# Transformer block: retention mixer, pooled windows and top-4 expert feed-forward layer

A Trainium2 kernel in raw Bass, and a series of changes to it. Each change is traced through the code, then its result is given.

The kernel mixes 512 tokens first and then runs a gated expert layer in which each expert takes up to 88 tokens per block. Expert weights stream through `ring` in twelve chunks per expert, eight for gate and up and four for down; the scalar and vector engines split each chunk into a high and a low half for the tensor engine. Chunk `nth(s, c)` is counted in `slot_loaded`, `high_ready`, `low_ready` and `chunk_used`, and the expert steps are counted in semaphores such as `gu_taken`, `act32_ready` and `act_ready`. Pool adds finished expert rows into `acc` by an indirect accumulating DMA, except those of the last expert's first block, which go through `y_last` and a matmul. Experts with more than 88 tokens get further blocks in `further_blocks`, where every engine runs either `one` or `skip` for block n and the `more` semaphores keep the engines in step.

## The inputs

The reference program's inputs, by name, type and shape:

~~~text
x: float32 [1, 512, 1024]
norm_mix_w: float32 [1, 1024]
w_in: float32 [1, 1024, 2560]
ret_norm_w: float32 [1, 512]
w_pool: float32 [1, 4, 128, 128]
pool_scale: float32 [1, 512]
w_out: float32 [1, 1024, 1024]
norm_ffn_w: float32 [1, 1024]
w_router: float32 [1, 1024, 32]
b_router: float32 [1, 32]
w_gu: float32 [1, 32, 1024, 2048]
b_gu: float32 [1, 32, 2048]
w_down: float32 [1, 32, 1024, 1024]
b_down: float32 [1, 32, 1024]
norm_final_w: float32 [1024]
~~~

## The kernel

This version passes the check below. Parts that the changes do not touch are left out, as marked.

~~~python
from contextlib import ExitStack
import concourse.bass as bass
from concourse import mybir
ALU = mybir.AluOpType
ACT = mybir.ActivationFunctionType
AX_X = mybir.AxisListType.X
F32 = mybir.dt.float32
BF16 = mybir.dt.bfloat16
F16 = mybir.dt.float16
I32 = mybir.dt.int32
U32 = mybir.dt.uint32
P = 128
CAP = 88
EPS = 1e-6
TOP_K = 4
WINDOWS = (2, 4, 8, 16)
LIMIT = 7.0
ALPHA = 1.702
CHUNK = 64
SCALE_X = 16.0
SCALE_W = 32.0
SCALE_A = 64.0
SCALE_G = 1024.0
UNSCALE = 1.0 / (SCALE_X * SCALE_W)
def build_program(nc, x, norm_mix_w, w_in, ret_norm_w, w_pool, pool_scale, w_out, norm_ffn_w, w_router,
                  b_router, w_gu, b_gu, w_down, b_down, norm_final_w, rope, decay, small, out):
    _, S, D = x.shape
    E = w_router.shape[2]
    F = w_down.shape[2]
    NT = S // P
    KD = D // P
    W = w_in.shape[2] // 5
    H = W // P
    NF = 2 * F // P
    BLOCKS = -(-S // CAP)
    RANKS = BLOCKS * CAP
    DUMMY = S + RANKS
    GU_CH = KD
    DN_CH = F // P // 2
    CH = GU_CH + DN_CH
    RAW = CH // 2
    SLOT = 2 * F
    GB = 4
    PER = NF // GB
    assert D == F and W == 512 and H == 4 and NT == 4 and GU_CH == 8 and S == 512 and PER * CAP <= 512 and CAP <= P - E
    acc = nc.dram_tensor("acc", [DUMMY, D], F32, kind="Internal").ap()
    nothing = nc.dram_tensor("nothing", [1, P], F32, kind="Internal").ap()
    with ExitStack() as ctx:
        def sb(name, shape, dt=F32):
            return ctx.enter_context(nc.sbuf_tensor(name, shape, dt))
        def sem(name):
            return ctx.enter_context(nc.semaphore(name))
        ring = sb("ring", [P, CH, SLOT])
        arena = sb("arena", [P, 24160])
        at = [0]
        def region(cols):
            at[0] += cols
            return arena[:, at[0] - cols:at[0]]
# ... lines 59 to 75 left out
        PADS = 16
# ... lines 77 to 97 left out
        BD = P - E
# ... lines 99 to 102 left out
        fin_w = reg_r[:, 0:1024]
        sm = sb("sm", [P, small.shape[1]])
        ident = sm[:, 0:128]
        tri_f = sm[:, 128:256]
        iota32 = sm[:, 256:288]
        token = sm[:, 288:288 + NT]
        slot_base = sm[:, 292:292 + BLOCKS]
        corr = sm[:, 320:384].rearrange("p (g c) -> p g c", g=H)
        ranks = sm[:, 384:384 + RANKS]
        tri = sb("tri", [P, P], BF16)
        ones = sb("ones", [P, P], BF16)
        wp_sb = sb("wp_sb", [P, H, P])
        wr_sb = sb("wr_sb", [P, KD, E])
        br_sb = sb("br_sb", [P, E])
# ... lines 117 to 145 left out
        ps = ctx.enter_context(nc.psum_tensor("ps", [P, 8, 512], F32))
# ... lines 147 to 168 left out
        def bank(key):
            return ps[:, bank_of[key], :]
        def take(pe, key):
            if turn_of[key]:
                pe.wait_ge(bank_free[bank_of[key]], turn_of[key])
        def emptied(eng, key):
            eng.wait_ge(bank_free[bank_of[key]], turn_of[key] + 1)
        def free(ins, key):
            ins.then_inc(bank_free[bank_of[key]], 1)
# ... lines 178 to 248 left out
        sig_ready = sem("sig_ready")
        act_ready = sem("act_ready")
        yT_ready = sem("yT_ready")
        row_turned = sem("row_turned")
        row_ready = sem("row_ready")
        meta_made = sem("meta_made")
        meta_done = sem("meta_done")
        meta_ready = sem("meta_ready")
        slot_gate_ready = sem("slot_gate_ready")
        slot_placed = sem("slot_placed")
        slot_row_ready = sem("slot_row_ready")
        acc_stored = sem("acc_stored")
        acc_loaded = [sem(f"acc_loaded{t}") for t in range(NT)]
        scattered = sem("scattered")
        more = {k: sem(f"more_{k}") for k in ("high", "low", "used", "onehot", "gathered", "xT", "biased",
                                              "glu", "lin", "prod", "sig", "act32", "ah", "act", "yT", "turned",
                                              "row", "stored", "meta_done", "meta", "slot_gate", "slot_place", "slot_row")}
        more_loaded = [sem(f"more_loaded{s}") for s in range(RAW)]
        passed = sem("passed")
        tail_loaded = sem("tail_loaded")
        wg_turned = sem("wg_turned")
        wgT_ready = sem("wgT_ready")
        pad_cleared = sem("pad_cleared")
        bias_done = sem("bias_done")
        acc_ready = sem("acc_ready")
# ... lines 274 to 278 left out
        WIN_RAW = (0, 2, 4, 0, 2)
        WIN_SPLIT = (6, 8, 6, 8, 0)
        def win(c):
            return ring[:, WIN_RAW[c]:WIN_RAW[c] + 2, :].rearrange("p s c -> p (s c)")
        def win_split(c):
            return ring[:, WIN_SPLIT[c]:WIN_SPLIT[c] + 2, :].bitcast(F16)
        def win_half(a, half):
            return a[..., half * KD * W // 2:(half + 1) * KD * W // 2]
        def wout(k):
            j = (k + 4) % 8
            return ring[:, 4 + j // 2, (j % 2) * D:(j % 2 + 1) * D]
        def phase(c):
            return (c - DN_CH) % RAW
        def nth(s, c):
            return CH * s + c - DN_CH
        def load_gu(sp, k, e, slot):
            return sp.dma_start(ring[:, slot, :],
                                w_gu[0, bass.ds(e, 1), k * P:(k + 1) * P, :].rearrange("a p c -> (a p) c"))
        def load_dn(sp, j, e, slot):
            src = w_down[0, bass.ds(e, 1), 2 * j * P:2 * (j + 1) * P, :].rearrange("a (j p) c -> p (a j) c", p=P)
            return sp.dma_start(ring[:, slot, :].rearrange("p (j c) -> p j c", j=2), src)
        def split_of(slot):
            return ring[:, RAW + (slot + 2) % RAW, :].bitcast(F16).rearrange("p (i c) -> p i c", i=2)
        def act_high(act, slot):
            return act.activation(split_of(slot)[:, 0, :], ring[:, slot, :], ACT.Copy, scale=SCALE_W)
        def dve_low(dve, slot):
            return dve.scalar_tensor_tensor(split_of(slot)[:, 1, :], ring[:, slot, :], SCALE_W,
                                            split_of(slot)[:, 0, :], ALU.mult, ALU.subtract)
        MISC = ps[:, 6:8, :]
        GU = ps[:, 0:4, 0:PER * CAP]
        YT = ps[:, 4:6, 0:4 * CAP]
# ... lines 310 to 316 left out
        def product(pe, o, w, col, src, k, start, stop):
            for n, (i, j) in enumerate(((0, 0), (0, 1), (1, 0))):
                mm = pe.matmul(o, w[:, i, col:col + P], src[:, j, k, :], start=start and n == 0,
                               stop=stop and n == 2, skip_group_check=True)
            return mm
# ... lines 322 to 327 left out
        def gu_tile(b, j):
            return 2 * b + j if j < 2 else NF // 2 + 2 * b + j - 2
# ... lines 330 to 335 left out
        def pe_down(pe, slot, f):
            for d in range(KD):
                mm = product(pe, YT[:, d // 4, (d % 4) * CAP:(d % 4 + 1) * CAP], split_of(slot),
                             (f % 2) * D + d * P, actT, f, f == 0 and d % 4 == 0, f == KD - 1)
            return mm
        def pe_turn_rows(pe):
            for d in range(KD):
                mm = pe.transpose(MISC[0:CAP, d // 4, (d % 4) * P:(d % 4 + 1) * P], yT[:, d, :], ident)
            return mm
        def dve_onehot(dve, e, first_rank):
            return dve.tensor_tensor(
                onehot, ranks[:, bass.ds(first_rank, CAP)].unsqueeze(1).to_broadcast([P, NT, CAP]),
                rank1[:, bass.ds(e, 1), :].rearrange("p a t -> p (a t)").unsqueeze(2).to_broadcast([P, NT, CAP]),
                ALU.is_equal)
        def act_xT(act, q, i):
            src = (MISC if i == 0 else YT)[:, :, 0:4 * CAP]
            return act.activation(xT[:, q, i].rearrange("p (a k) c -> p a (k c)", a=2), src, ACT.Copy)
        def act_meta(act, e):
            return act.activation(slot_meta[0:CAP, bass.ds(e, 1), :].rearrange("p a c -> p (a c)"),
                                  MISC[0:CAP, 1, 4 * CAP:4 * CAP + 3], ACT.Copy)
        def pool_slot_gate(pool, e):
            return pool.tensor_tensor(slot_gate[0:CAP, bass.ds(e, 1)],
                                      slot_meta[0:CAP, bass.ds(e, 1), 0:1].rearrange("p a c -> p (a c)"),
                                      slot_meta[0:CAP, bass.ds(e, 1), 1:2].rearrange("p a c -> p (a c)"), ALU.add)
        def pool_slot_place(pool, e, b):
            return pool.tensor_tensor(slot_place[0:CAP, bass.ds(e, 1)],
                                      slot_meta[0:CAP, bass.ds(e, 1), 2:3].rearrange("p a c -> p (a c)"),
                                      slot_base[0:CAP, bass.ds(b, 1)], ALU.add)
        def pool_slot_row(pool, e):
            return pool.tensor_copy(slot_row[0:CAP, :], slot_place[0:CAP, bass.ds(e, 1)])
        def pool_scatter(pool):
            return pool.indirect_dma_start(out=acc, out_offset=bass.IndirectOffsetOnAxis(ap=slot_row[0:CAP, 0:1], axis=0),
                                           in_=y_row[0:CAP, :], in_offset=None, compute_op=ALU.add)
        def dve_bias(dve, e):
            return dve.scalar_tensor_tensor(
                gub.rearrange("p b h (j c) -> p b (h j) c", j=2), GU.rearrange("p b (j c) -> p b j c", j=PER), UNSCALE,
                bguT[:, bass.ds(e, 1), :].rearrange("p a (b j) -> p (a b) j", b=GB).unsqueeze(3)
                .to_broadcast([P, GB, PER, CAP]), ALU.mult, ALU.add)
        def dve_glu(dve):
            return dve.tensor_scalar(gub[:, :, 0], gub[:, :, 0], LIMIT, None, ALU.min)
        def dve_lin(dve):
            return dve.tensor_scalar(gub[:, :, 1], gub[:, :, 1], LIMIT, -LIMIT, ALU.min, ALU.max)
        def dve_prod(dve):
            return dve.scalar_tensor_tensor(gub[:, :, 1], gub[:, :, 1], 1.0, gub[:, :, 0], ALU.add, ALU.mult)
        def dve_act32(dve):
            return dve.scalar_tensor_tensor(gub[:, :, 1], gub[:, :, 1], SCALE_A, sig, ALU.mult, ALU.mult)
        def act_ah(act):
            return act.activation(actT[:, 0].rearrange("p (b j) c -> p b (j c)", b=GB), gub[:, :, 1], ACT.Copy)
        def dve_al(dve):
            return dve.tensor_tensor(actT[:, 1].rearrange("p (b j) c -> p b (j c)", b=GB), gub[:, :, 1],
                                     actT[:, 0].rearrange("p (b j) c -> p b (j c)", b=GB), ALU.subtract)
        def act_sig(act):
            return act.activation(sig, gub[:, :, 0], ACT.Sigmoid, scale=ALPHA)
        def act_yT(act, half):
            return act.activation(yT[:, 4 * half:4 * half + 4, :].rearrange("p k c -> p (k c)"),
                                  YT[:, half, :], ACT.Copy, scale=1.0 / (SCALE_A * SCALE_W * SCALE_G))
        def act_row(act, half, rows, scale):
            return act.activation(rows[0:CAP, half * 512:(half + 1) * 512], MISC[0:CAP, half, :], ACT.Copy, scale=scale)
        def further_blocks(eng, block, skip_block, setup=None):
            most = eng.value_load(count_max_i[0:1, 0:1], min_val=0, max_val=S)
            with eng.If(most > CAP):
                if setup:
                    setup()
                with eng.Fori(0, E) as e:
                    c = eng.value_load(count_i[0:1, bass.ds(e, 1)], min_val=0, max_val=S)
                    with eng.Fori(1, BLOCKS) as b:
                        with eng.If(c > b * CAP):
                            block(e, b, e * (BLOCKS - 1) + b)
                            eng.sem_inc(passed, 1)
                        with eng.Else():
                            skip_block(e * (BLOCKS - 1) + b)
                        eng.nop()
                    eng.nop()
                eng.nop()
            with eng.Else():
                eng.nop()
            eng.nop()
            return most
        block = ctx.enter_context(nc.Block())
        @block.sync
        def _(sp):
            def load_x(t):
                sp.dma_start(x_sb[:, t, :], xt_d[:, t, :]).then_inc(x_loaded[t], 16)
            def load_win0(half):
                src = w_in[0, half * D // 2:(half + 1) * D // 2, 0:W].rearrange("(k p) c -> p k c", p=P)
                dst = win_half(win(0), half).rearrange("p (k c) -> p k c", k=KD // 2)
                sp.dma_start(dst, src).then_inc(win_loaded[0] if half else win0_loaded, 16)
            load_x(0)
            load_win0(0)
# ... lines 425 to 443 left out
            def early(n):
                if n < GU_CH:
                    load_gu(sp, n, 0, n % RAW).then_inc(slot_loaded[n % RAW], 16)
                else:
                    load_gu(sp, n - GU_CH, 1, n % RAW).then_inc(slot_loaded[n % RAW], 16)
            def chunk(s, c):
                slot = phase(c)
                sp.wait_ge(low_ready, nth(s, c) - RAW + 1)
                ins = load_gu(sp, c, s, slot) if c < GU_CH else load_dn(sp, c - GU_CH, s - 1, slot)
                ins.then_inc(slot_loaded[slot], 16)
# ... lines 454 to 474 left out
            for t in range(NT):
                sp.wait_ge(x2_ready, t + 1)
                sp.dma_start(acc[t * P:(t + 1) * P, :], x_sb[:, t, :]).then_inc(acc_stored, 16)
            for c in range(DN_CH, CH):
                chunk(1, c)
# ... lines 480 to 482 left out
            for j in range(DN_CH):
                slot = phase(j)
                sp.wait_ge(low_ready, nth(E, j) - RAW + 1)
                load_dn(sp, j, E - 1, slot).then_inc(slot_loaded[slot], 16)
            sp.wait_ge(counts_ready, 1)
            sp.wait_ge(low_ready, CH * E)
            def one(e, b, n):
                for c in range(CH):
                    if c >= RAW:
                        sp.wait_ge(more["low"], CH * (n - 1) + c - RAW + 1)
                    ins = load_gu(sp, c, e, c % RAW) if c < GU_CH else load_dn(sp, c - GU_CH, e, c % RAW)
                    ins.then_inc(more_loaded[c % RAW], 16)
                sp.wait_ge(more["stored"], 16 * n)
            def skip(n):
                for s in range(RAW):
                    sp.sem_inc(more_loaded[s], 32)
            further_blocks(sp, one, skip)
            sp.wait_ge(scattered, 16 * (E - 1))
            for t in range(NT):
                sp.dma_start(x_sb[:, t, :], acc[t * P:(t + 1) * P, :]).then_inc(acc_loaded[t], 16)
            for t in range(NT):
                sp.wait_ge(out_ready, t + 1)
# ... lines 505 to 507 left out
        def _(pool):
# ... lines 509 to 519 left out
            for n, g in enumerate(reversed(range(H))):
# ... lines 521 to 525 left out
                while w < WINDOWS[g]:
                    dst = psum_a if src is not psum_a else psum_b
                    pool.tensor_tensor(dst[:, w:PADS + S], src[:, w:PADS + S], src[:, 0:PADS + S - w], ALU.add)\
                        .then_inc(pool_step, 1)
                    pool.memset(dst[:, 0:w], 0.0).then_inc(pool_step, 1)
                    step += 2
                    pool.wait_ge(pool_step, step)
                    src = dst
                    w *= 2
                pool.tensor_tensor(src[:, PADS:2 * PADS], src[:, PADS:2 * PADS], corr[:, g, :], ALU.mult)\
                    .then_inc(window_ready, 1)
            pool.wait_ge(small_loaded, 16)
            pool.wait_ge(acc_stored, 16 * NT)
            def add_rows(e):
                pool.wait_ge(meta_ready, e + 1)
                pool_slot_gate(pool, e).then_inc(slot_gate_ready, 1)
                pool_slot_place(pool, e, 0).then_inc(slot_placed, 1)
                pool.wait_ge(slot_placed, e + 1)
                if e:
                    pool.wait_ge(scattered, 16 * e)
                pool_slot_row(pool, e).then_inc(slot_row_ready, 1)
                pool.wait_ge(slot_row_ready, e + 1)
                pool.wait_ge(row_ready, 2 * e + 2)
                pool_scatter(pool).then_inc(scattered, 16)
# ... lines 550 to 552 left out
            def last_added():
                pool.wait_ge(scattered, 16 * (E - 1))
            def one(e, b, n):
                pool.wait_ge(more["meta"], n)
                pool_slot_gate(pool, E).then_inc(more["slot_gate"], 1)
                pool_slot_place(pool, E, b).then_inc(more["slot_place"], 1)
                pool.wait_ge(acc_stored, 16 * NT)
                pool.wait_ge(more["slot_place"], n)
                pool_slot_row(pool, E).then_inc(more["slot_row"], 1)
                pool.wait_ge(acc_stored, 16 * NT)
                pool.wait_ge(more["slot_row"], n)
                pool.wait_ge(more["row"], n)
                pool_scatter(pool).then_inc(more["stored"], 16)
                pool.wait_ge(more["stored"], 16 * n)
            def skip(n):
                pool.sem_inc(more["slot_gate"], 1)
                pool.sem_inc(more["slot_place"], 1)
                pool.sem_inc(more["slot_row"], 1)
                pool.dma_start(nothing, small[0:1, 0:P]).then_inc(more["stored"], 16)
                pool.wait_ge(more["stored"], 16 * n)
            further_blocks(pool, one, skip, last_added)
        @block.scalar
        def _(act):
            act.dma_start(nm_row, norm_mix_w[0:1, :].to_broadcast([P, D])).then_inc(nm_loaded, 16)
            act.dma_start(sm[:, :], small).then_inc(small_loaded, 16)
            act.dma_start(bgu_raw[:, :], b_gu[0].rearrange("e (q c) -> (e q) c", q=4)).then_inc(bgu_loaded, 16)
            with nc.allow_non_contiguous_dma(reason="512 weights, one on each partition and group"):
                act.dma_start(ps_w[:, :], pool_scale[0].rearrange("(g p) -> p g", p=P)).then_inc(norms_loaded, 16)
            act.wait_ge(eps_made, 1)
# ... lines 582 to 619 left out
            def high_win0(half):
                act.wait_ge(win_loaded[0] if half else win0_loaded, 16)
                act.activation(win_half(win_split(0)[:, 0], half), win_half(win(0), half), ACT.Copy,
                               scale=SCALE_W).then_inc(win_high, 1)
# ... lines 624 to 634 left out
            def qk(n):
                act.wait_ge(qk_turned, n + 1)
                dst = (qT if n < 4 else kT)[:, :, (n % 4) * P:(n % 4 + 1) * P]
                ins = act.activation(dst, bank(("qk", n)).rearrange("p (h c) -> p h c", h=H), ACT.Copy)
                free(ins, ("qk", n))
            def gate_sig(t):
                act.wait_ge(z_done, 8 + t + 1)
                act.activation(gate_sb[:, t, :], bank(("z", 8 + t)), ACT.Sigmoid, scale=UNSCALE).then_inc(sig_gate, 1)
# ... lines 643 to 690 left out
            def high_part(t):
                act.wait_ge(xn2_ready, t + 1)
                act.activation(parts[:, 0, t, :], xn2[:, t % 2], ACT.Copy, scale=SCALE_X).then_inc(hi_ready, 1)
# ... lines 694 to 701 left out
            def high(s, c):
                slot = phase(c)
                act.wait_ge(slot_loaded[slot], 32 * s + 16 * ((c - DN_CH) // RAW) + 16)
                act.wait_ge(chunk_used, nth(s, c) - RAW + 1)
                act_high(act, slot).then_inc(high_ready, 1)
            def first_high(c):
                act.wait_ge(slot_loaded[c], 16)
                act.wait_ge(*((z_done, 20), (scores_done, 16), (out_done, 8))[c // 2])
                act_high(act, c).then_inc(high_ready, 1)
# ... lines 711 to 723 left out
            def columns(e, q, i):
                act.wait_ge(gathered, 2 * e + 2 - i)
                act_xT(act, q, i).then_inc(xT_ready, 1)
            def slots(e):
                act.wait_ge(meta_done, e + 1)
                act_meta(act, e).then_inc(meta_ready, 1)
# ... lines 730 to 734 left out
            act.dma_start(y_last[BD:P, :], b_down[0]).then_inc(tail_loaded, 16)
            def turned_y(done):
                act.wait_ge(chunk_used, done)
                for half in range(2):
                    act_yT(act, half).then_inc(yT_ready, 1)
            def finish_rows(e, first=False):
                act.wait_ge(row_turned, e + 1)
                act.wait_ge(slot_gate_ready, e + 1)
                if not first:
                    act.wait_ge(scattered, 16 * e)
                for half in range(2):
                    act_row(act, half, y_row, slot_gate[0:CAP, bass.ds(e, 1)]).then_inc(row_ready, 1)
            def sigmoid(e):
                act.wait_ge(glu_ready, e + 1)
                act_sig(act).then_inc(sig_ready, 1)
            def act_high_part(e):
                act.wait_ge(act32_ready, e + 1)
                act_ah(act).then_inc(ah_ready, 1)
            def stage(s, q, first=False, last=False, more_meta=True):
                high(s, 0)
                high(s, 1)
                sigmoid(s - 1)
                high(s, 2)
                turned_y(nth(s, 0))
                high(s, 3)
                act_high_part(s - 1)
                high(s, 4)
                high(s, 5)
                high(s, 6)
                finish_rows(s - 2, first)
                high(s, 7)
                if not last:
                    columns(s + 1, 1 - q, 1)
                high(s, 8)
                high(s, 9)
                high(s, 10)
                if not last:
                    columns(s + 1, 1 - q, 0)
                    if more_meta:
                        slots(s + 1)
                high(s, 11)
# ... lines 776 to 797 left out
            high(1, 11)
            stage(2, 0, first=True)
            stage(3, 1)
            with act.Fori(2, E // 2 - 1) as h:
                stage(2 * h, 0)
                stage(2 * h + 1, 1)
            stage(E - 2, 0, more_meta=False)
            stage(E - 1, 1, last=True)
            sigmoid(E - 1)
            high(E, 0)
            high(E, 1)
            turned_y(nth(E, 0))
            act_high_part(E - 1)
            high(E, 2)
            high(E, 3)
            act.wait_ge(wg_turned, 1)
            act.activation(wgT, ps[:, 0, :], ACT.Copy).then_inc(wgT_ready, 1)
            finish_rows(E - 2)
            act.wait_ge(pad_cleared, 1)
            turned_y(CH * E)
            act.wait_ge(row_turned, E)
            for half in range(2):
                act_row(act, half, y_last, SCALE_G).then_inc(row_ready, 1)
            act.wait_ge(counts_ready, 1)
            def last_added():
                act.wait_ge(scattered, 16 * (E - 1))
            def one(e, b, n):
# ... lines 825 to 829 left out
                for i in (1, 0):
                    act.wait_ge(more["gathered"], 2 * n - i)
                    act_xT(act, 0, i).then_inc(more["xT"], 1)
                act.wait_ge(more["meta_done"], n)
                act_meta(act, E).then_inc(more["meta"], 1)
                for c in range(GU_CH):
                    more_high(c)
                act.wait_ge(more["glu"], n)
                act_sig(act).then_inc(more["sig"], 1)
                act.wait_ge(more["act32"], n)
                act_ah(act).then_inc(more["ah"], 1)
                for c in range(GU_CH, CH):
                    more_high(c)
                act.wait_ge(more["used"], CH * n)
                for half in range(2):
                    act_yT(act, half).then_inc(more["yT"], 1)
                act.wait_ge(more["turned"], n)
                act.wait_ge(more["slot_gate"], n)
                for half in range(2):
                    ins = act_row(act, half, y_row, slot_gate[0:CAP, E:E + 1])
                ins.then_inc(more["row"], 1)
                act.wait_ge(more["stored"], 16 * n)
            def skip(n):
                act.sem_inc(more["high"], CH)
                for k in ("meta", "sig", "ah"):
                    act.sem_inc(more[k], 1)
                act.sem_inc(more["row"], 1)
                for k in ("xT", "yT"):
                    act.sem_inc(more[k], 2)
            further_blocks(act, one, skip, last_added)
            for t in range(NT):
                act.wait_ge(acc_ready, 2 * t + 2)
                act.activation(o_row[:, t, :], x_sb[:, t, :], ACT.Square, accum_out=ss[:, 12 + t, 0:1])\
                    .then_inc(ss_ready, 1)
                root(1, D)
        @block.tensor
        def _(pe):
# ... lines 867 to 880 left out
            def z(n):
                c = min(n // 4, 4)
                pe.wait_ge(win_low, 2 * c + (2 if c == 0 else 1))
                if c == 1:
                    pe.wait_ge(win_pool_low, 1)
# ... lines 886 to 914 left out
            def scores(h):
                for i in range(NT):
# ... lines 917 to 919 left out
                    pe.matmul(bank(("s", h, i))[:, 0:S - i * P], kT[:, h, i * P:(i + 1) * P], qT[:, h, i * P:S],
                              start=True, stop=True).then_inc(scores_done, 1)
            def pv(h):
                pe.wait_ge(sT_ready, NT * (h + 1))
# ... lines 924 to 1028 left out
            def gather(e, i):
                pe.wait_ge(onehot_ready, e + 1)
                pe_gather(pe, i).then_inc(gathered, 1)
            def make_meta(e):
                pe_meta(pe, e).then_inc(meta_done, 1)
# ... lines 1034 to 1038 left out
            def turn_rows(e):
                pe.wait_ge(yT_ready, 2 * e + 2)
                pe_turn_rows(pe).then_inc(row_turned, 1)
            def gate_up(s, q, k, c):
                pe.wait_ge(low_ready, nth(s, c) + 1)
                for b in range(GB):
                    mm = pe_gu(pe, phase(c), q, k, b)
                mm.then_inc(chunk_used, 1)
            def down(s, j, c):
                pe.wait_ge(low_ready, nth(s, c) + 1)
                for f in (2 * j, 2 * j + 1):
                    mm = pe_down(pe, phase(c), f)
                mm.then_inc(chunk_used, 1)
            def stage(s, q, last=False, more_meta=True):
                pe.wait_ge(xT_ready, 2 * s + 2)
                pe.wait_ge(gu_taken, s)
                for k in range(4):
                    gate_up(s, q, k, k)
                if not last:
                    pe.wait_ge(meta_ready, s + 1)
                turn_rows(s - 2)
                gate_up(s, q, 4, 4)
                if not last:
                    gather(s + 1, 1)
                for k in range(5, KD):
                    gate_up(s, q, k, k)
                if not last:
                    pe.wait_ge(row_ready, 2 * s - 2)
                    if more_meta:
                        make_meta(s + 1)
                    gather(s + 1, 0)
                    pe.wait_ge(xT_ready, 2 * s + 3)
                pe.wait_ge(act_ready, s)
                for j in range(DN_CH):
                    down(s, j, GU_CH + j)
# ... lines 1074 to 1094 left out
            pe.wait_ge(xT_ready, 5)
            pe.wait_ge(act_ready, 1)
            for j in range(DN_CH):
                down(1, j, GU_CH + j)
            stage(2, 0)
            stage(3, 1)
            for h in range(2, E // 2 - 1):
                stage(2 * h, 0)
                stage(2 * h + 1, 1)
            stage(E - 2, 0, more_meta=False)
            stage(E - 1, 1, last=True)
            pe.wait_ge(routed, 2)
            pe.wait_ge(gu_taken, E)
# ... lines 1108 to 1110 left out
            pe.wait_ge(yT_ready, 2 * E - 2)
            pe.wait_ge(act_ready, E)
            down(E, 0, 0)
            down(E, 1, 1)
# ... lines 1115 to 1120 left out
            def last_added():
                pe.wait_ge(scattered, 16 * (E - 1))
                pe.wait_ge(wgT_ready, 1)
                pe.wait_ge(row_ready, 2 * E)
            def one(e, b, n):
                pe.wait_ge(more["onehot"], n)
                pe_meta(pe, e).then_inc(more["meta_done"], 1)
                for i in (1, 0):
                    pe_gather(pe, i).then_inc(more["gathered"], 1)
                pe.wait_ge(more["xT"], 2 * n)
                for k in range(KD):
                    pe.wait_ge(more["low"], CH * (n - 1) + k + 1)
# ... lines 1133 to 1136 left out
                for j in range(DN_CH):
                    pe.wait_ge(more["low"], CH * (n - 1) + GU_CH + j + 1)
                    for f in (2 * j, 2 * j + 1):
                        mm = pe_down(pe, (GU_CH + j) % RAW, f)
                    mm.then_inc(more["used"], 1)
                pe.wait_ge(more["yT"], 2 * n)
                pe.wait_ge(more["meta"], n)
                pe_turn_rows(pe).then_inc(more["turned"], 1)
                pe.wait_ge(more["stored"], 16 * n)
            def skip(n):
                pe.sem_inc(more["gathered"], 2)
                pe.sem_inc(more["meta_done"], 1)
                pe.sem_inc(more["used"], CH)
                pe.sem_inc(more["turned"], 1)
            further_blocks(pe, one, skip, last_added)
            pe.wait_ge(wgT_ready, 1)
            pe.wait_ge(tail_loaded, 32)
            pe.wait_ge(row_ready, 2 * E)
            for m in range(2 * NT):
                t, half = m // 2, m % 2
                pe.matmul(ps[:, m, :], wgT[:, t * P:(t + 1) * P], y_last[:, half * 512:(half + 1) * 512],
                          start=True, stop=True).then_inc(bias_done, 1)
        @block.vector
        def _(dve):
            steps = [0]
            def step(ins):
                ins.then_inc(dve_step, 1)
                steps[0] += 1
                dve.wait_ge(dve_step, steps[0])
# ... lines 1166 to 1187 left out
            def low_win(c, half):
                dve.wait_ge(win_high, 2 * c + half + 1)
                dve.scalar_tensor_tensor(win_half(win_split(c)[:, 1], half), win_half(win(c), half), SCALE_W,
                                         win_half(win_split(c)[:, 0], half), ALU.mult, ALU.subtract).then_inc(win_low, 1)
# ... lines 1192 to 1216 left out
            def rotate(n):
# ... lines 1218 to 1231 left out
                emptied(dve, ("z", n))
                dve.tensor_tensor(dst, dst, tmp, ALU.add).then_inc(rot_ready, 1)
            def silu(t):
                dve.wait_ge(sig_gate, t + 1)
# ... lines 1236 to 1281 left out
            def pooled(n):
                g = H - 1 - n
                dve.wait_ge(window_ready, n + 1)
                s = psum_a if g % 2 == 0 else psum_b
                dve.scalar_tensor_tensor(pT[:, g, PADS:PADS + S], s[:, PADS:PADS + S], 1.0 / WINDOWS[g],
                                         pT[:, g, PADS:PADS + S], ALU.mult, ALU.subtract).then_inc(pooled_ready, 1)
# ... lines 1288 to 1318 left out
            def low(s, c):
                dve.wait_ge(high_ready, nth(s, c) + 1)
                dve_low(dve, phase(c)).then_inc(low_ready, 1)
            def choose(t):
# ... lines 1323 to 1334 left out
                dve.tensor_copy(chosen_b[:, t, :], chosen[:, t, :]).then_inc(chosen_ready, 1)
                dve.tensor_scalar(negmax[:, t:t + 1], top8[:, t, 0:1], -1.0, None, ALU.mult).then_inc(top_ready, 1)
            for n in range(4):
                low(0, DN_CH + n)
# ... lines 1339 to 1359 left out
            def gates_and_meta():
                every = [P, NT, TOP_K, E]
                dve.wait_ge(exp_ready, NT)
                step(dve.reciprocal(einv[:, :], esum[:, :]))
                step(dve.tensor_tensor(gates[:, :, :], expo[:, :, :], einv[:, :].unsqueeze(2).to_broadcast([P, NT, TOP_K]),
                                       ALU.mult))
                step(dve.tensor_tensor(of_kth, is_kth, gates[:, :, :].unsqueeze(3).to_broadcast(every), ALU.mult))
                step(dve.tensor_reduce(gdense, of_kth.rearrange("p t k e -> p t e k"), AX_X, ALU.add))
                step(dve.tensor_scalar(meta[:, :, :, 0], gdense.rearrange("p t e -> p e t"), SCALE_G, None, ALU.mult))
                step(dve.scalar_tensor_tensor(meta[:, :, :, 1], gdense.rearrange("p t e -> p e t"), SCALE_G,
                                              meta[:, :, :, 0], ALU.mult, ALU.subtract))
                step(dve.tensor_tensor(meta[:, :, :, 2], token.unsqueeze(1).to_broadcast([P, E, NT]), rank1[:, :, :],
                                       ALU.subtract))
                dve.sem_inc(routed, 1)
                step(dve.memset(wg[:, :, 0:BD], 0.0))
                step(dve.tensor_tensor(wg[:, :, 0:CAP], ranks[:, 0:CAP].unsqueeze(1).to_broadcast([P, NT, CAP]),
                                       rank1[:, E - 1, :].unsqueeze(2).to_broadcast([P, NT, CAP]), ALU.is_equal))
                step(dve.tensor_tensor(wg[:, :, 0:CAP], wg[:, :, 0:CAP], gdense[:, :, E - 1].unsqueeze(2).to_broadcast([P, NT, CAP]), ALU.mult))
                dve.sem_inc(routed, 1)
            def biased(e, done, first=False):
                dve.wait_ge(chunk_used, done)
                if not first:
                    dve.wait_ge(act_ready, e)
                dve_bias(dve, e).then_inc(gu_taken, 1)
            def clamped(e):
                dve.wait_ge(gu_taken, e + 1)
                dve_glu(dve).then_inc(glu_ready, 1)
                dve_lin(dve).then_inc(lin_ready, 1)
            def multiplied(e):
                dve.wait_ge(glu_ready, e + 1)
                dve.wait_ge(lin_ready, e + 1)
                dve_prod(dve).then_inc(prod_ready, 1)
            def activated(e):
                dve.wait_ge(prod_ready, e + 1)
                dve.wait_ge(sig_ready, e + 1)
                dve_act32(dve).then_inc(act32_ready, 1)
            def act_low_part(e):
                dve.wait_ge(ah_ready, e + 1)
                dve_al(dve).then_inc(act_ready, 1)
            def next_onehot(e):
                dve.wait_ge(meta_done, e)
                dve_onehot(dve, e, 0).then_inc(onehot_ready, 1)
            def stage(s, last=False):
                low(s, 0)
                multiplied(s - 1)
                low(s, 1)
                activated(s - 1)
                low(s, 2)
                if not last:
                    next_onehot(s + 1)
                low(s, 3)
                low(s, 4)
                act_low_part(s - 1)
                for c in range(5, 10):
                    low(s, c)
                if last:
                    biased(s, nth(s, GU_CH))
                    low(s, 10)
                    clamped(s)
                    low(s, 11)
                else:
                    low(s, 10)
                    biased(s, nth(s, GU_CH))
                    low(s, 11)
                    clamped(s)
            dve.memset(y_last[64:BD, :], 0.0).then_inc(pad_cleared, 1)
            gates_and_meta()
            low(0, 10)
            low(0, 11)
            next_onehot(1)
            low(1, 0)
            low(1, 1)
            low(1, 2)
            biased(0, GU_CH, first=True)
            low(1, 3)
            clamped(0)
            low(1, 4)
            multiplied(0)
            low(1, 5)
            activated(0)
# ... lines 1440 to 1445 left out
            low(1, 10)
            biased(1, nth(1, GU_CH))
            low(1, 11)
            clamped(1)
# ... lines 1450 to 1462 left out
            low(E, 3)
            def one(e, b, n):
                dve_onehot(dve, e, b * CAP).then_inc(more["onehot"], 1)
                for c in range(GU_CH):
                    dve.wait_ge(more["high"], CH * (n - 1) + c + 1)
                    dve_low(dve, c % RAW).then_inc(more["low"], 1)
                dve.wait_ge(more["used"], CH * (n - 1) + GU_CH)
                dve_bias(dve, e).then_inc(more["biased"], 1)
                dve.wait_ge(more["biased"], n)
                dve_glu(dve).then_inc(more["glu"], 1)
                dve_lin(dve).then_inc(more["lin"], 1)
# ... lines 1474 to 1479 left out
                dve.wait_ge(more["ah"], n)
                dve_al(dve).then_inc(more["act"], 1)
                for c in range(GU_CH, CH):
                    dve.wait_ge(more["high"], CH * (n - 1) + c + 1)
                    dve_low(dve, c % RAW).then_inc(more["low"], 1)
                dve.wait_ge(more["stored"], 16 * n)
            def skip(n):
                dve.sem_inc(more["low"], CH)
                for k in ("onehot", "biased", "glu", "lin", "prod", "act32", "act"):
                    dve.sem_inc(more[k], 1)
            def last_activated():
                dve.wait_ge(act_ready, E)
            further_blocks(dve, one, skip, last_activated)
            dve.wait_ge(tail_loaded, 32)
            def add_last(t):
                for half in range(2):
                    dve.wait_ge(bias_done, 2 * t + half + 1)
                    xs = x_sb[:, t, half * 512:(half + 1) * 512]
                    dve.tensor_tensor(xs, ps[:, 2 * t + half, :], xs, ALU.add).then_inc(acc_ready, 1)
            def finish(t):
                inverse_root(12 + t, 1, D)
                dve.scalar_tensor_tensor(o_row[:, t, :], x_sb[:, t, :], rstd[:, 12 + t, 0:1], fin_w,
                                         ALU.mult, ALU.mult).then_inc(out_ready, 1)
# ... lines 1503 to 1508 left out
_INS = ['x', 'norm_mix_w', 'w_in', 'ret_norm_w', 'w_pool', 'pool_scale', 'w_out', 'norm_ffn_w', 'w_router',
        'b_router', 'w_gu', 'b_gu', 'w_down', 'b_down', 'norm_final_w']
def shape_constants(seq):
# ... lines 1512 to 1518 left out
    sn = np.concatenate([-s, s], 1).reshape(nt, P, P).transpose(1, 0, 2).reshape(P, -1)
    rope = (np.concatenate([cc, sn], 1) * UNSCALE).astype(np.float32)
    m, n = np.arange(P)[:, None], np.arange(seq)[None, :]
    seen = (n // CHUNK) >= (m // CHUNK)
    heads = []
    for h in range(4):
        log_g = np.log1p(-np.exp2(-5.0 - h))
        heads.append(np.where(seen, np.exp(log_g * np.abs(n - m)), 0.0) * P ** -0.5)
    decay = np.concatenate(heads, 1).astype(np.float32)
    blocks = -(-seq // CAP)
    small = np.zeros((P, 384 + blocks * CAP), np.float32)
    small[:, 0:128] = np.eye(P)
    small[:, 128:256] = np.triu(np.ones((P, P)), 1)
    small[:, 256:288] = np.arange(32)
    small[:, 288:292] = np.arange(P)[:, None] + P * np.arange(nt)[None, :] - (seq - 1)
    small[:, 292:292 + blocks] = (seq + np.arange(P))[:, None] + CAP * np.arange(blocks)[None, :]
    for g, w in enumerate(WINDOWS):
        small[:, 320 + 16 * g:336 + 16 * g] = w / np.minimum(np.arange(16) + 1, w)
    small[:, 384:] = np.arange(blocks * CAP) + 1
    return {"rope": rope, "decay": decay, "small": small}
def kernel(**inputs):
    import numpy as _np
    import concourse.bacc as _bacc
    from concourse import mybir as _mybir
    from concourse.bass_utils import run_bass_kernel_spmd as _run
    nc = _bacc.Bacc("TRN2", target_bir_lowering=False, num_devices=1)
    arrays, args = {}, []
    for name in _INS:
        a = _np.ascontiguousarray(inputs[name])
        arrays[f"in_{name}_dram"] = a
        args.append(nc.dram_tensor(f"in_{name}_dram", a.shape, _mybir.dt.from_np(a.dtype), kind="ExternalInput").ap())
    for name, a in shape_constants(inputs["x"].shape[1]).items():
        arrays[f"const_{name}_dram"] = a
        args.append(nc.dram_tensor(f"const_{name}_dram", a.shape, _mybir.dt.from_np(a.dtype), kind="ExternalInput").ap())
    shape = inputs["x"].shape
    args.append(nc.dram_tensor("out_0_dram", shape, _mybir.dt.float32, kind="ExternalOutput").ap())
# ... lines 1555 to 1558 left out
~~~

## The check

Each version is built for the chip and then run in the instruction-level simulator with its race detector on. The run must end, and the outputs must be finite and agree with the reference within bounds. A version can fail by a data race (a PSUM bank conflict among them), a semaphore race, a deadlock, NaN or inf, wrong values, a read of memory that it has not written, or a refusal by the build. The simulator fills memory that was never written with NaN and refuses most reads of bytes that still belong to an earlier tile.

## Change 1, to the kernel above

~~~diff
--- before.py
+++ after.py
@@ -1098,7 +1098,7 @@
                 down(1, j, GU_CH + j)
             stage(2, 0)
             stage(3, 1)
-            for h in range(2, E // 2 - 1):
+            with pe.Fori(2, E // 2 - 1) as h:
                 stage(2 * h, 0)
                 stage(2 * h + 1, 1)
             stage(E - 2, 0, more_meta=False)
@@ -1430,7 +1430,7 @@
             low(1, 0)
             low(1, 1)
             low(1, 2)
-            biased(0, GU_CH, first=True)
+            biased(0, GU_CH)
             low(1, 3)
             clamped(0)
             low(1, 4)
~~~

The change turns the tensor engine's Python loop over middle stages into pe.Fori and drops first=True from the call biased(0, GU_CH). Two things are to be checked: whether each threshold and address in stage is right when s derives from the loop register, and whether the wait on act_ready for 0 is accepted by the build and passes at once.

`phase(c)` is `(c - DN_CH) % RAW` and takes no s, so the ring slots, `q`, `k` and `f` inside `gate_up` and `down` stay Python integers. The stage number enters thresholds: `nth(s, c)` is 12s + c - 4, and `2 * s + 2`, `2 * s - 2` and `s + 1` are linear too, like those the scalar engine forms from `act.Fori(2, E // 2 - 1)`. The one helper that puts the expert into an address is `pe_meta(pe, e)`, and `one` calls it with the register of `eng.Fori(0, E)`. The loop takes the same h values as the Python range. Each stage still adds 12 to `chunk_used`, 2 to `gathered` and 1 each to `meta_done` and `row_turned`.

`act_ready` starts at 0, and in the printed lines only the `dve_al` of `act_low_part` raises it. `dve.wait_ge(act_ready, 0)` is an ordinary greater-or-equal wait with the constant 0, which a count that is never below 0 meets at once. The wait for `chunk_used` to reach 8 stands before it, so `dve_bias` still follows expert 0's eight gate-and-up chunks, and `gu_taken` rises once for `clamped(0)`.

Verdict: it passes the check.

Result: the version passed the check.

## Change 2, on top of change 1

This one passes the check and is taken as given; some later changes start from it.

~~~diff
--- before.py
+++ after.py
@@ -1376,9 +1376,9 @@
                                        rank1[:, E - 1, :].unsqueeze(2).to_broadcast([P, NT, CAP]), ALU.is_equal))
                 step(dve.tensor_tensor(wg[:, :, 0:CAP], wg[:, :, 0:CAP], gdense[:, :, E - 1].unsqueeze(2).to_broadcast([P, NT, CAP]), ALU.mult))
                 dve.sem_inc(routed, 1)
-            def biased(e, done, first=False):
+            def biased(e, done):
                 dve.wait_ge(chunk_used, done)
-                if not first:
+                if not (isinstance(e, int) and e == 0):
                     dve.wait_ge(act_ready, e)
                 dve_bias(dve, e).then_inc(gu_taken, 1)
             def clamped(e):
~~~

## Change 3, to the kernel above

~~~diff
--- before.py
+++ after.py
@@ -34,7 +34,8 @@
     NF = 2 * F // P
     BLOCKS = -(-S // CAP)
     RANKS = BLOCKS * CAP
-    DUMMY = S + RANKS
+    SCAT = 96
+    DUMMY = S + RANKS + SCAT - CAP
     GU_CH = KD
     DN_CH = F // P // 2
     CH = GU_CH + DN_CH
@@ -107,6 +108,7 @@
         iota32 = sm[:, 256:288]
         token = sm[:, 288:288 + NT]
         slot_base = sm[:, 292:292 + BLOCKS]
+        spare_row = sm[:, 298:299]
         corr = sm[:, 320:384].rearrange("p (g c) -> p g c", g=H)
         ranks = sm[:, 384:384 + RANKS]
         tri = sb("tri", [P, P], BF16)
@@ -257,6 +259,7 @@
         slot_gate_ready = sem("slot_gate_ready")
         slot_placed = sem("slot_placed")
         slot_row_ready = sem("slot_row_ready")
+        spare_placed = sem("spare_placed")
         acc_stored = sem("acc_stored")
         acc_loaded = [sem(f"acc_loaded{t}") for t in range(NT)]
         scattered = sem("scattered")
@@ -364,8 +367,8 @@
         def pool_slot_row(pool, e):
             return pool.tensor_copy(slot_row[0:CAP, :], slot_place[0:CAP, bass.ds(e, 1)])
         def pool_scatter(pool):
-            return pool.indirect_dma_start(out=acc, out_offset=bass.IndirectOffsetOnAxis(ap=slot_row[0:CAP, 0:1], axis=0),
-                                           in_=y_row[0:CAP, :], in_offset=None, compute_op=ALU.add)
+            return pool.indirect_dma_start(out=acc, out_offset=bass.IndirectOffsetOnAxis(ap=slot_row[0:SCAT, 0:1], axis=0),
+                                           in_=y_row[0:SCAT, :], in_offset=None, compute_op=ALU.add)
         def dve_bias(dve, e):
             return dve.scalar_tensor_tensor(
                 gub.rearrange("p b h (j c) -> p b (h j) c", j=2), GU.rearrange("p b (j c) -> p b j c", j=PER), UNSCALE,
@@ -740,7 +743,9 @@
             def finish_rows(e, first=False):
                 act.wait_ge(row_turned, e + 1)
                 act.wait_ge(slot_gate_ready, e + 1)
-                if not first:
+                if first:
+                    act.wait_ge(pad_cleared, 2)
+                else:
                     act.wait_ge(scattered, 16 * e)
                 for half in range(2):
                     act_row(act, half, y_row, slot_gate[0:CAP, bass.ds(e, 1)]).then_inc(row_ready, 1)
@@ -813,7 +818,7 @@
             act.wait_ge(wg_turned, 1)
             act.activation(wgT, ps[:, 0, :], ACT.Copy).then_inc(wgT_ready, 1)
             finish_rows(E - 2)
-            act.wait_ge(pad_cleared, 1)
+            act.wait_ge(pad_cleared, 2)
             turned_y(CH * E)
             act.wait_ge(row_turned, E)
             for half in range(2):
@@ -1423,6 +1428,7 @@
                     low(s, 11)
                     clamped(s)
             dve.memset(y_last[64:BD, :], 0.0).then_inc(pad_cleared, 1)
+            dve.memset(y_row[64:SCAT, :], 0.0).then_inc(pad_cleared, 1)
             gates_and_meta()
             low(0, 10)
             low(0, 11)
@@ -1531,6 +1537,7 @@
     small[:, 128:256] = np.triu(np.ones((P, P)), 1)
     small[:, 256:288] = np.arange(32)
     small[:, 288:292] = np.arange(P)[:, None] + P * np.arange(nt)[None, :] - (seq - 1)
+    small[:, 298] = seq + blocks * CAP + np.arange(P) - CAP
     small[:, 292:292 + blocks] = (seq + np.arange(P))[:, None] + CAP * np.arange(blocks)[None, :]
     for g, w in enumerate(WINDOWS):
         small[:, 320 + 16 * g:336 + 16 * g] = w / np.minimum(np.arange(16) + 1, w)
~~~

The change widens pool_scatter to SCAT rows, lengthens acc, defines spare_row with its constants, and clears y_row[64:SCAT] before the first finish_rows. Two things are to be checked: whether the memset of y_row[64:SCAT] lies between the last earlier use of those bytes and the first act_row, and whether slot_row[CAP:SCAT] holds written, distinct, in-range rows of acc at every pool_scatter.

`pad_cleared` gets one increment from the memset of `y_last` and one from that of `y_row`. `finish_rows` waits for 2 when `first` is set, so the first `act_row` into `y_row[0:CAP]` follows the zeros in partitions 64–95. `act_row` covers partitions 0–87 only, which leaves 88–95 at zero for the scatter. The data side is written.

The index side is `slot_row[0:SCAT, 0:1]`, 96 partitions. `pool_slot_row` fills `slot_row[0:CAP, :]`, 88 of them. The constants for the other eight are right: column 298 holds 1040–1047 on partitions 88–95, and `acc` has 1048 rows. But `spare_row` is only a view of `sm` and `spare_placed` only a semaphore. Both names are new, and the diff holds nothing but their definitions, so nothing carries the constants into `slot_row`.

In `add_rows(0)` pool writes partitions 0–87, waits for `slot_row_ready` and for `row_ready` at 2, and starts `pool_scatter`. That DMA reads eight indices that were never written, which the simulator refuses.

Verdict: it reads memory that it has not written, or goes out of bounds.

Result: the version read memory that it had not written, or went out of bounds.

~~~text
RuntimeError: Attempt to read data for sbuf tensor slot_row (id: 39) accessed memory that's partially uninitialized
~~~

## Change 4, on top of change 2

~~~diff
--- before.py
+++ after.py
@@ -44,7 +44,6 @@
     PER = NF // GB
     assert D == F and W == 512 and H == 4 and NT == 4 and GU_CH == 8 and S == 512 and PER * CAP <= 512 and CAP <= P - E
     acc = nc.dram_tensor("acc", [DUMMY, D], F32, kind="Internal").ap()
-    nothing = nc.dram_tensor("nothing", [1, P], F32, kind="Internal").ap()
     with ExitStack() as ctx:
         def sb(name, shape, dt=F32):
             return ctx.enter_context(nc.sbuf_tensor(name, shape, dt))
@@ -403,7 +402,7 @@
                             block(e, b, e * (BLOCKS - 1) + b)
                             eng.sem_inc(passed, 1)
                         with eng.Else():
-                            skip_block(e * (BLOCKS - 1) + b)
+                            skip_block()
                         eng.nop()
                     eng.nop()
                 eng.nop()
@@ -493,7 +492,7 @@
                     ins = load_gu(sp, c, e, c % RAW) if c < GU_CH else load_dn(sp, c - GU_CH, e, c % RAW)
                     ins.then_inc(more_loaded[c % RAW], 16)
                 sp.wait_ge(more["stored"], 16 * n)
-            def skip(n):
+            def skip():
                 for s in range(RAW):
                     sp.sem_inc(more_loaded[s], 32)
             further_blocks(sp, one, skip)
@@ -556,20 +555,19 @@
                 pool.wait_ge(more["meta"], n)
                 pool_slot_gate(pool, E).then_inc(more["slot_gate"], 1)
                 pool_slot_place(pool, E, b).then_inc(more["slot_place"], 1)
+                pool.wait_ge(more["slot_place"], n)
                 pool.wait_ge(acc_stored, 16 * NT)
-                pool.wait_ge(more["slot_place"], n)
                 pool_slot_row(pool, E).then_inc(more["slot_row"], 1)
+                pool.wait_ge(more["slot_row"], n)
+                pool.wait_ge(more["row"], 2 * n)
                 pool.wait_ge(acc_stored, 16 * NT)
-                pool.wait_ge(more["slot_row"], n)
-                pool.wait_ge(more["row"], n)
                 pool_scatter(pool).then_inc(more["stored"], 16)
                 pool.wait_ge(more["stored"], 16 * n)
-            def skip(n):
+            def skip():
                 pool.sem_inc(more["slot_gate"], 1)
                 pool.sem_inc(more["slot_place"], 1)
                 pool.sem_inc(more["slot_row"], 1)
-                pool.dma_start(nothing, small[0:1, 0:P]).then_inc(more["stored"], 16)
-                pool.wait_ge(more["stored"], 16 * n)
+                pool.sem_inc(more["stored"], 16)
             further_blocks(pool, one, skip, last_added)
         @block.scalar
         def _(act):
@@ -846,15 +844,13 @@
                 act.wait_ge(more["turned"], n)
                 act.wait_ge(more["slot_gate"], n)
                 for half in range(2):
-                    ins = act_row(act, half, y_row, slot_gate[0:CAP, E:E + 1])
-                ins.then_inc(more["row"], 1)
+                    act_row(act, half, y_row, slot_gate[0:CAP, E:E + 1]).then_inc(more["row"], 1)
                 act.wait_ge(more["stored"], 16 * n)
-            def skip(n):
+            def skip():
                 act.sem_inc(more["high"], CH)
                 for k in ("meta", "sig", "ah"):
                     act.sem_inc(more[k], 1)
-                act.sem_inc(more["row"], 1)
-                for k in ("xT", "yT"):
+                for k in ("xT", "yT", "row"):
                     act.sem_inc(more[k], 2)
             further_blocks(act, one, skip, last_added)
             for t in range(NT):
@@ -1143,7 +1139,7 @@
                 pe.wait_ge(more["meta"], n)
                 pe_turn_rows(pe).then_inc(more["turned"], 1)
                 pe.wait_ge(more["stored"], 16 * n)
-            def skip(n):
+            def skip():
                 pe.sem_inc(more["gathered"], 2)
                 pe.sem_inc(more["meta_done"], 1)
                 pe.sem_inc(more["used"], CH)
@@ -1483,13 +1479,11 @@
                     dve.wait_ge(more["high"], CH * (n - 1) + c + 1)
                     dve_low(dve, c % RAW).then_inc(more["low"], 1)
                 dve.wait_ge(more["stored"], 16 * n)
-            def skip(n):
+            def skip():
                 dve.sem_inc(more["low"], CH)
                 for k in ("onehot", "biased", "glu", "lin", "prod", "act32", "act"):
                     dve.sem_inc(more[k], 1)
-            def last_activated():
-                dve.wait_ge(act_ready, E)
-            further_blocks(dve, one, skip, last_activated)
+            further_blocks(dve, one, skip)
             dve.wait_ge(tail_loaded, 32)
             def add_last(t):
                 for half in range(2):
~~~

The change replaces pool's dummy DMA by a sem_inc, counts more["row"] twice per block, reorders pool waits and removes last_activated. Two things are to be checked: whether more["row"] and more["stored"] advance equally on computed and skipped blocks and match their waits, and whether the vector engine's writes in one are ordered behind its last dve_al without the act_ready wait.

In `one` each of the two `act_row` calls adds 1 to `more["row"]`; `skip` adds 2 through `("xT", "yT", "row")`. Pool waits for `2 * n`, with n = 5e + b, so block n's scatter needs both of its own halves. In the code a computed block adds 16 to `more["stored"]` by a scatter that pool waits out, and a skipped one adds 16 by `sem_inc`. The waits on `slot_place` and `acc_stored` swap, yet both still precede `pool_slot_row`, and those on `slot_row` and `row` precede the scatter.

The last `dve_al` uses `gub` and `actT` and brings `act_ready` to E. In `one`, `dve_bias` writes `gub` behind `more["used"]` at `CH * (n - 1) + GU_CH`. The tensor engine raises that semaphore inside `further_blocks`, after passing `pe.wait_ge(act_ready, E)` ahead of `down(E, 0, 0)`. The block's own `dve_al` comes later still. Ahead of `dve_bias`, `dve_low` writes `ring`, and `dve_onehot` writes `onehot`, which `stage` already writes before `act_low_part(s - 1)`. Neither touches what the last `dve_al` uses.

Verdict: it passes the check.

Result: the version passed the check.

## Change 5, on top of change 2

~~~diff
--- before.py
+++ after.py
@@ -44,7 +44,6 @@
     PER = NF // GB
     assert D == F and W == 512 and H == 4 and NT == 4 and GU_CH == 8 and S == 512 and PER * CAP <= 512 and CAP <= P - E
     acc = nc.dram_tensor("acc", [DUMMY, D], F32, kind="Internal").ap()
-    nothing = nc.dram_tensor("nothing", [1, P], F32, kind="Internal").ap()
     with ExitStack() as ctx:
         def sb(name, shape, dt=F32):
             return ctx.enter_context(nc.sbuf_tensor(name, shape, dt))
@@ -403,7 +402,7 @@
                             block(e, b, e * (BLOCKS - 1) + b)
                             eng.sem_inc(passed, 1)
                         with eng.Else():
-                            skip_block(e * (BLOCKS - 1) + b)
+                            skip_block()
                         eng.nop()
                     eng.nop()
                 eng.nop()
@@ -493,7 +492,7 @@
                     ins = load_gu(sp, c, e, c % RAW) if c < GU_CH else load_dn(sp, c - GU_CH, e, c % RAW)
                     ins.then_inc(more_loaded[c % RAW], 16)
                 sp.wait_ge(more["stored"], 16 * n)
-            def skip(n):
+            def skip():
                 for s in range(RAW):
                     sp.sem_inc(more_loaded[s], 32)
             further_blocks(sp, one, skip)
@@ -556,20 +555,19 @@
                 pool.wait_ge(more["meta"], n)
                 pool_slot_gate(pool, E).then_inc(more["slot_gate"], 1)
                 pool_slot_place(pool, E, b).then_inc(more["slot_place"], 1)
+                pool.wait_ge(more["slot_place"], n)
                 pool.wait_ge(acc_stored, 16 * NT)
-                pool.wait_ge(more["slot_place"], n)
                 pool_slot_row(pool, E).then_inc(more["slot_row"], 1)
+                pool.wait_ge(more["slot_row"], n)
+                pool.wait_ge(more["row"], 2 * n)
                 pool.wait_ge(acc_stored, 16 * NT)
-                pool.wait_ge(more["slot_row"], n)
-                pool.wait_ge(more["row"], n)
                 pool_scatter(pool).then_inc(more["stored"], 16)
                 pool.wait_ge(more["stored"], 16 * n)
-            def skip(n):
+            def skip():
                 pool.sem_inc(more["slot_gate"], 1)
                 pool.sem_inc(more["slot_place"], 1)
                 pool.sem_inc(more["slot_row"], 1)
-                pool.dma_start(nothing, small[0:1, 0:P]).then_inc(more["stored"], 16)
-                pool.wait_ge(more["stored"], 16 * n)
+                pool.sem_inc(more["stored"], 16)
             further_blocks(pool, one, skip, last_added)
         @block.scalar
         def _(act):
@@ -806,9 +804,9 @@
             sigmoid(E - 1)
             high(E, 0)
             high(E, 1)
-            turned_y(nth(E, 0))
             act_high_part(E - 1)
             high(E, 2)
+            turned_y(nth(E, 0))
             high(E, 3)
             act.wait_ge(wg_turned, 1)
             act.activation(wgT, ps[:, 0, :], ACT.Copy).then_inc(wgT_ready, 1)
@@ -846,15 +844,13 @@
                 act.wait_ge(more["turned"], n)
                 act.wait_ge(more["slot_gate"], n)
                 for half in range(2):
-                    ins = act_row(act, half, y_row, slot_gate[0:CAP, E:E + 1])
-                ins.then_inc(more["row"], 1)
+                    act_row(act, half, y_row, slot_gate[0:CAP, E:E + 1]).then_inc(more["row"], 1)
                 act.wait_ge(more["stored"], 16 * n)
-            def skip(n):
+            def skip():
                 act.sem_inc(more["high"], CH)
                 for k in ("meta", "sig", "ah"):
                     act.sem_inc(more[k], 1)
-                act.sem_inc(more["row"], 1)
-                for k in ("xT", "yT"):
+                for k in ("xT", "yT", "row"):
                     act.sem_inc(more[k], 2)
             further_blocks(act, one, skip, last_added)
             for t in range(NT):
@@ -1143,7 +1139,7 @@
                 pe.wait_ge(more["meta"], n)
                 pe_turn_rows(pe).then_inc(more["turned"], 1)
                 pe.wait_ge(more["stored"], 16 * n)
-            def skip(n):
+            def skip():
                 pe.sem_inc(more["gathered"], 2)
                 pe.sem_inc(more["meta_done"], 1)
                 pe.sem_inc(more["used"], CH)
@@ -1483,13 +1479,11 @@
                     dve.wait_ge(more["high"], CH * (n - 1) + c + 1)
                     dve_low(dve, c % RAW).then_inc(more["low"], 1)
                 dve.wait_ge(more["stored"], 16 * n)
-            def skip(n):
+            def skip():
                 dve.sem_inc(more["low"], CH)
                 for k in ("onehot", "biased", "glu", "lin", "prod", "act32", "act"):
                     dve.sem_inc(more[k], 1)
-            def last_activated():
-                dve.wait_ge(act_ready, E)
-            further_blocks(dve, one, skip, last_activated)
+            further_blocks(dve, one, skip)
             dve.wait_ge(tail_loaded, 32)
             def add_last(t):
                 for half in range(2):
~~~

The change reworks skipped-block counting, removes last_activated, and moves turned_y(nth(E, 0)) behind act_high_part(E - 1) and high(E, 2). Two things are to be checked: whether the vector engine's writes in one are ordered behind its last dve_al, and whether act_high_part(E - 1) writes actT only after the down calls of stage E - 1 have read it.

In `one`, `dve_bias` writes `gub` behind `more["used"]`, which the tensor engine raises only inside `further_blocks`, after `pe.wait_ge(act_ready, E)`. The E-th `dve_al` has completed by then, so dropping `last_activated` leaves that order intact. `more["row"]` balances too: 2 per computed block, 2 per skipped one, against `2 * n`.

`nth(s, c)` is 12s + c - 4. In stage E - 1 the eight `gate_up` chunks bring `chunk_used` to 12E - 8. The four `down` chunks, which read expert E - 2's `actT`, bring it to 12E - 4. `turned_y(nth(E, 0))` waits for 12E - 4, but now stands behind `act_high_part(E - 1)`.

What remains ahead of that write is `high(E, 1)`, which waits for 12E - 3 - 6 + 1 = 12E - 8, and `act32_ready` at E, which goes back to `biased(E - 1, nth(E - 1, GU_CH))`, again 12E - 8. Neither covers a `down` chunk of stage E - 1. `act_ah` overwrites `actT[:, 0]` with expert E - 1's values while `pe_down` for f = 0 can still be reading expert E - 2's: a data race on `actT`.

Verdict: it fails with a data race.

Result: the version failed with a data race.

~~~text
RaceCondition: Single-core race (core 0)
WRITE(arena) without proper synchronization with prior op READ(arena) which is PE instruction #21250, but this WRITE is only synchronized with PE instructions through #21226.
Prior Instruction I-7908 :  PE Matmult out=[dt.float32@ps_set+2824:[[4096, 128], [1, 88]]] in=[dt.float16@arena_set+11008:[[48320, 128], [1, 88]], dt.float16@ring_set+27520:[[49152, 128], [1, 128]]] start_tensor_calc=False stop_tensor_calc=False tile_size=(128, 128) tile_position=(0, 0) 
Current Instruction I-1609 : ACT Activation wait:S[act32_ready]>=32 out=[dt.float16@arena_set+11008:[[48320, 128], [1, 704]]] in=[dt.float32@arena_set+6384:[[24160, 128], [352, 4], [1, 176]], 0, 1, 0] func=ActivationFunctionType.Copy  update:S[ah_ready]++1
~~~
